# A change to a kernel

A Trainium2 kernel in raw Bass. Each change is traced through the code before it is run; then its result is given, and at the end why.

## The inputs

From the reference program:

~~~python
D_MODEL = 1024
BATCH = 1
SEQ = 2048
DEPTH = 1
CTX_LEN = 256
GRID_W = 64
RMS_EPS = 1e-6
ROPE_BASE = 10000.0
GDN_HEADS = 4
GDN_DK = 128
GDN_DV = 128
GDN_QK_W = GDN_HEADS * GDN_DK
GDN_V_W = GDN_HEADS * GDN_DV
CONV_W = 5
CHUNK = 64
N_DIR = 2
FNET_GROUPS = 4
FNET_GROUP_CH = 64
FNET_W = FNET_GROUPS * FNET_GROUP_CH
NA_HEADS = 4
NA_DH = 64
NA_W = NA_HEADS * NA_DH
WIN_R = 8
WIN_C = 16
N_BRANCH = 3
N_EXPERTS = 16
EC_CAPACITY_FACTOR = 2
D_EXPERT = 1024
IN_SPLITS = (GDN_QK_W, GDN_QK_W, GDN_V_W, GDN_V_W, N_DIR * GDN_HEADS, N_DIR * GDN_HEADS,
             FNET_W, NA_W, NA_W, NA_W, N_BRANCH * D_MODEL)
N_IN = sum(IN_SPLITS)
kernel_name = 'hybrid_gdn_fnet_natten_ec_moe_dit'
_drawn_inputs = setup_inputs
def setup_inputs(seed: int = 0) -> dict:
    key = jax.random.key(seed)
    ks = jax.random.split(key, 26)
    f32 = jnp.float32
    L, D = DEPTH, D_MODEL
    nrm = lambda k, shape, s: jax.random.normal(k, shape, f32) * s
    dt = jnp.exp(jax.random.uniform(ks[11], (L, N_DIR, GDN_HEADS), f32, math.log(1e-3), math.log(1e-1)))
    return {
        'x': nrm(ks[0], (BATCH, SEQ, D), 1.0),
        'c': nrm(ks[1], (BATCH, D), 1.0),
        'ctx': nrm(ks[2], (BATCH, CTX_LEN, D), 1.0),
        'c_ctx': nrm(ks[3], (D,), 1.0),
        'w_mod': nrm(ks[4], (L, D, 6 * D), 0.5 * D ** -0.5),
        'b_mod': nrm(ks[5], (L, 6 * D), 0.01),
        'norm1_w': 1.0 + nrm(ks[6], (L, D), 0.1),
        'norm2_w': 1.0 + nrm(ks[7], (L, D), 0.1),
        'w_in': nrm(ks[8], (L, D, N_IN), D ** -0.5),
        'conv_w': nrm(ks[9], (L, CONV_W, 2 * GDN_QK_W + GDN_V_W), CONV_W ** -0.5),
        'a_log': jnp.log(jax.random.uniform(ks[10], (L, N_DIR, GDN_HEADS), f32, 1.0, 16.0)),
        'dt_bias': dt + jnp.log(-jnp.expm1(-dt)),
        'gdn_norm_w': 1.0 + nrm(ks[12], (L, GDN_DV), 0.1),
        'na_qn_w': 1.0 + nrm(ks[13], (L, NA_DH), 0.1),
        'na_kn_w': 1.0 + nrm(ks[14], (L, NA_DH), 0.1),
        'na_rpb': nrm(ks[15], (L, NA_HEADS, 2 * WIN_R - 1, 2 * WIN_C - 1), 0.1),
        'w_br_a': nrm(ks[16], (L, GDN_V_W, D), GDN_V_W ** -0.5),
        'w_br_b': nrm(ks[17], (L, FNET_W, D), FNET_W ** -0.5),
        'w_br_c': nrm(ks[18], (L, NA_W, D), NA_W ** -0.5),
        'w_out': nrm(ks[19], (L, D, D), D ** -0.5),
        'w_router': nrm(ks[20], (L, D, N_EXPERTS), D ** -0.5),
        'w_e_gate': nrm(ks[21], (L, N_EXPERTS, D, D_EXPERT), D ** -0.5),
        'w_e_up': nrm(ks[22], (L, N_EXPERTS, D, D_EXPERT), D ** -0.5),
        'w_e_down': nrm(ks[23], (L, N_EXPERTS, D_EXPERT, D), D_EXPERT ** -0.5),
    }
def setup_inputs(seed=0):
    import zlib
    import numpy as np
    out = dict(_drawn_inputs(seed))
    spreads = {}
    factors = {'ctx': 4.319,
     'b_mod': 6.684,
     'norm2_w': 3.073,
     'a_log': 4.632,
     'gdn_norm_w': 5.456,
     'na_qn_w': 8.0,
     'na_kn_w': 8.0,
     'na_rpb': 8.0}
    for name, (base, spread) in spreads.items():
        noise = np.random.default_rng([zlib.crc32(name.encode()), seed]).standard_normal(out[name].shape)
        drawn = base * np.exp(spread * noise) if base else spread * noise
        out[name] = __import__('jax').numpy.asarray(drawn.astype(out[name].dtype))
    for name, factor in factors.items():
        out[name] = (out[name] * factor).astype(out[name].dtype)
    return out
~~~

## The kernel

This version passes the check below. Parts that the changes do not touch are left out, as marked.

~~~python
from collections import namedtuple
from contextlib import ExitStack
import numpy as np
import concourse.bass as bass
from concourse import mybir
F32 = mybir.dt.float32
U32 = mybir.dt.uint32
I32 = mybir.dt.int32
F32R = mybir.dt.float32r
ACT = mybir.ActivationFunctionType
ALU = mybir.AluOpType
AX_X = mybir.AxisListType.X
P = 128
D = 1024
KD = D // P
CTX = 256
SEQ = 2048
T = CTX + SEQ
NT = T // P
CT = CTX // P
LT = SEQ // P
POS = NT + CT
EPS = 1e-6
H = 4
# ... lines 25 to 36 left out
CAP = 2 * SEQ // E
# ... lines 38 to 65 left out
    def __init__(self, eng, sem, start=0):
        self.eng, self.sem, self.start, self.n = eng, sem, start, 0
# ... lines 68 to 102 left out
def delta_inputs(nc, g, consts, eps):
    with ExitStack() as c:
# ... lines 105 to 145 left out
        with nc.Block() as block:
# ... lines 147 to 466 left out
            def _(dve):
# ... lines 468 to 525 left out
                def window(new, one, two):
                    two = two if two and two[1] < 2 else None
# ... lines 528 to 536 left out
def mixer(nc, g):
# ... lines 538 to 561 left out
    def place(i, k):
        odd, hp = k // 2, k % 2
        r = 2 * i + odd
        if isinstance(i, int):
            rs = min(max(r - WR // 2, 0), ROWS - WR)
            shift = r - rs
            vi = (rs - rs % 2) // 2
            return r, rs, vi, rs % 2, WR - 1 - shift
        return r, r - WR // 2, i - WR // 4, odd, WR - 1 - WR // 2
# ... lines 571 to 588 left out
    with ExitStack() as c:
# ... lines 590 to 599 left out
        bank = psum(nc, c, "mix_ps", (P, 8, 512))
        sm = sems(nc, c, "mi", "wt blk blkc ev evc z0 z1 tok vcp acp sq sum root rec nrm v")
        sd = sems(nc, c, "de", "par ea ay beta own sum ex tr row st")
        sa = sems(nc, c, "at", "pad z rp sk bt0 qb sc cx add mx nm ex rc tp ptd pta o oe ot ote st0 st1")
# ... lines 604 to 640 left out
        with nc.Block() as block:
# ... lines 642 to 693 left out
            def _(pool):
# ... lines 695 to 714 left out
                pool.wait_ge(sm.nrm, NT)
                units(nc.gpsimd, body)
            @block.tensor
            def _(pe):
# ... lines 719 to 738 left out
                def decay_sums():
                    pe.wait_ge(sd.own, 27)
                    pe.wait_ge(sm.acp, NT)
# ... lines 742 to 773 left out
                def scores(i, k):
                    U, u = 4 * i + k, k % 2
                    _, rs, _, _, _ = place(i, k)
                    pe.wait_ge(sa.qb, U + 1)
                    wait(pe, sa.add, U - 1)
                    wait(pe, sa.cx, U - 1)
                    nc.tensor.matmul(loc[:, u, 0:LOC], qb[:, u], g.kn[:, k % 2, bass.ds(CTX + rs * GRID, LOC)], start=True, stop=True)
                    if early(i, k, 1):
                        pe.wait_ge(sf.m, 4 * CH)
                    nc.tensor.matmul(cx[:, u, 0:CTX], qb[:, u], g.kn[:, k % 2, 0:CTX], start=True, stop=True).then_inc(sa.sc, 1)
# ... lines 784 to 792 left out
                def values(i, k):
# ... lines 794 to 797 left out
                    wait(pe, sa.oe, U)
# ... lines 799 to 807 left out
                def turn_out(i, k):
                    U, u = 4 * i + k, k % 2
                    pe.wait_ge(sa.oe, U + 1)
# ... lines 811 to 866 left out
                pe.wait_ge(sm.root, NT)
# ... lines 868 to 872 left out
                pe.wait_ge(sm.nrm, NT)
# ... lines 874 to 876 left out
                pe.wait_ge(sm.vcp, NT)
# ... lines 878 to 889 left out
            def _(act):
# ... lines 891 to 903 left out
                def copy_channels(n):
                    act.wait_ge(sf.pa, n + 1)
                    a(ab[:, :, n].rearrange("p s (a x) -> p a s x", a=2),
                      pa[:, n % 2].rearrange("p (a s x) -> p a s x", a=2, s=2), ACT.Copy).then_inc(sf.ae, 1)
                def copy_row(j):
                    act.wait_ge(sf.rsum, j + 1)
                    a(flat_rows[:, j * 512:(j + 1) * 512], prow[:, j % 2], ACT.Copy).then_inc(sf.row, 1)
                def context(i, k):
# ... lines 912 to 914 left out
                    a(sb[:, u, LOC:KEYS], cx[:, u, 0:CTX], ACT.Copy).then_inc(sa.cx, 1)
# ... lines 916 to 921 left out
                def copy_pt(i, k):
# ... lines 923 to 925 left out
                    a(pt[:, u, KT // 2:KT], tp[:, 1, 0:KT // 2 * P].rearrange("p (n c) -> p n c", c=P), ACT.Copy).then_inc(sa.pta, 1)
                def out(i, k):
# ... lines 928 to 931 left out
                    a(ob[:, u], po[:, 0:P], ACT.Copy, scale=mx[:, u, 3:4]).then_inc(sa.oe, 1)
                def out_t(i, k):
# ... lines 934 to 936 left out
                    for e in range(2):
                        half = slice(e * DH, (e + 1) * DH)
                        a(oc[half, odd, hp], pot[half, half], ACT.Copy).then_inc(sa.ote, 1)
# ... lines 940 to 948 left out
                def copy_inner(q):
                    act.wait_ge(sf.py, q + 1)
                    wait(act, sf.pq, q - 1)
                    a(yf[:, q % 2], pa[:, q % 2], ACT.Copy).then_inc(sf.ye, 1)
# ... lines 953 to 956 left out
                for i in range(NT):
                    act.wait_ge(sm.tok, i + 1)
                    a(vb[:, i], ptok[:, i % 2, 0:2 * P], ACT.Copy).then_inc(sm.vcp, 1)
                    a(g.ab[:, i], ptok[:, i % 2, 2 * P:2 * P + 16], ACT.Copy).then_inc(sm.acp, 1)
                act.wait_ge(sm.acp, NT)
# ... lines 962 to 966 left out
                for n, (_, dst, ctx) in enumerate(REST, NZ):
                    for b in blocks(ctx):
                        if b == NL:
                            ctxs += 1
                            act.wait_ge(sm.blkc, ctxs)
                            a(dst[:, 0:CTX], ps[:, NL, 0:CTX], ACT.Copy).then_inc(sm.evc, 1)
                        else:
                            act.wait_ge(sm.blk, NL * n + b + 1)
                            t0 = LB[b][0] - (0 if ctx else CTX)
                            a(dst[:, t0:t0 + 512], ps[:, b], ACT.Copy).then_inc(sm.ev, 1)
# ... lines 977 to 984 left out
                        if (n, b) == (NZ + 1, 2):
                            act.wait_ge(sd.tr, 1)
                            a(erow, pdt.rearrange("p (d t) -> p d t", d=2), ACT.Copy).then_inc(sd.row, 1)
# ... lines 988 to 1013 left out
            def _(dve):
# ... lines 1015 to 1017 left out
                def decays():
                    own = Steps(dve, sd.own)
                    dve.wait_ge(sd.par, 32)
                    dve.wait_ge(sm.acp, NT)
# ... lines 1022 to 1052 left out
                    own.done(v.tensor_copy(gdf[:, :, NT:POS], gdf[:, :, 0:CT]))
                    dve.wait_ge(sd.beta, 1)
                    for d in range(2):
                        own.done(v.tensor_copy(g.beta[:, d, 0:NT], bet[:, :, d * H:(d + 1) * H]))
                    own.settle()
                    own.done(v.tensor_copy(g.beta[:, :, NT:POS], g.beta[:, :, 0:CT]))
# ... lines 1059 to 1077 left out
                def softmax(i, k):
                    U, u = 4 * i + k, k % 2
                    dr = place(i, k)[4]
# ... lines 1081 to 1089 left out
                def rest(i, k):
                    U, u = 4 * i + k, k % 2
                    dve.wait_ge(sa.ex, U + 1)
                    wait(dve, sa.oe, U - 1)
# ... lines 1094 to 1108 left out
                for i in range(NT):
# ... lines 1110 to 1126 left out
def delta_rule(nc, g):
    STEPS = NT
    LEVELS = range(1, N_LEV)
    NL = N_LEV - 1
    NV = NL - 1
# ... lines 1132 to 1137 stand in the diff
        def four(name, width=P):
            return [[sbuf(nc, c, f"{name}{d}{u}", [P, H, width]) for u in range(2)] for d in range(2)]
# ... lines 1140 to 1151 stand in the diff
        def heads(mask):
            return mask[:, None, :].broadcast_to([P, H, P])
# ... lines 1154 to 1162 left out
            return t[:].rearrange("p (a h) (b m) -> p a h b m", h=2, b=2)
# ... lines 1164 to 1176 stand in the diff
            def pos(d, n):
                return n if d == 0 else n * -1 + (POS - 1)
            def place(eng, d, n):
                return pos(d, n) if isinstance(n, int) else eng.snap(pos(d, n))
# ... lines 1181 to 1185 left out
            def _(sp):
# ... lines 1187 to 1195 left out
                    sp.dma_start(lvt[d][u][:], g.vt_d[at]).then_inc(sem, 16)
# ... lines 1197 to 1203 stand in the diff
                        if not isinstance(n, int) or n < STEPS - 2:
                            ahead = place(nc.sync, d, n + 2)
                            sem = (s[d].ld0, s[d].ld1)[u]
                            sp.wait_ge(s[d].qg, n + 1)
                            first_loads(d, ahead, u)
                            sp.wait_ge(s[d].kg, n + 1)
# ... lines 1210 to 1215 stand in the diff
                sp.wait_ge(g.tail.st, 32)
# ... lines 1217 to 1219 left out
                walk(nc.sync, step)
                for d in range(2):
                    store(d, STEPS - 1, pos(d, STEPS - 1), (STEPS - 1) % 2)
                for d in range(2):
                    sp.wait_ge(s[d].st0, 16 * STEPS // 2)
                    sp.wait_ge(s[d].st1, 16 * STEPS // 2)
                sp.wait_ge(sn.z, 16)
            @block.gpsimd
            def _(pool):
# ... lines 1229 to 1237 left out
                def renew(d, n, u):
                    q = s[d]
                    pool.wait_ge(q.vp, n + 1)
                    hold(pool, q.held)
                    copy(um[d][u][:], heads(g.ident)).then_inc(q.um, 1)
                def decays(d, n, u):
                    q = s[d]
                    at = place(nc.gpsimd, d, n)
                    loaded(pool, d, n, u)
                    wait(pool, q.dq, n)
                    tt(dec[d][:], gr[d][u][:], col(g.gsums, d, at), ALU.subtract).then_inc(q.df, 1)
                    pool.wait_ge(q.df, n + 1)
                    pool.wait_ge(q.bar, 1)
                    tt(dec[d][:], dec[d][:], heads(bar[:, d]), ALU.add).then_inc(q.cl, 1)
                def rates(d, n, u):
                    q = s[d]
                    at = place(nc.gpsimd, d, n)
                    pool.wait_ge(q.exp, n + 1)
                    wait(pool, q.mt, n)
                    tt(dq[d][:], dec[d][:], col(g.beta, d, at), ALU.mult).then_inc(q.dq, 1)
                def scale_keys(d, n, u):
                    q = s[d]
                    pool.wait_ge(q.eg, n + 1)
                    wait(pool, q.ks, n)
                    tt(ke[d][:], lk[d][u][:], gr[d][u][:], ALU.mult).then_inc(q.ke, 1)
                def scale(d, n, u):
                    q = s[d]
                    at = place(nc.gpsimd, d, n)
                    wait(pool, q.sup, n - 1)
                    hold(pool, q.held)
                    copy(el[d][u][:], gr[d][u][:, :, last_token(d):last_token(d) + 1]).then_inc(q.el, 1)
                    wait(pool, q.op, n)
# ... lines 1270 to 1281 stand in the diff
                    if old:
                        renew(0, n - 1, v)
                    scale_keys(0, n, u)
                    if new:
                        rates(0, n + 1, v)
                    scale(0, n, u)
                    if new:
                        decays(1, n + 1, v)
                    if old:
# ... lines 1291 to 1307 stand in the diff
                a = nc.scalar.activation
                def exponent(d, n, u):
                    act.wait_ge(s[d].cl, n + 1)
                    a(dec[d][:], dec[d][:], ACT.Exp).then_inc(s[d].exp, 1)
# ... lines 1312 to 1321 stand in the diff
                    act.wait_ge(q.t0, n + 1)
                    wait(act, q.pb, NL * (n - 1))
                    wait(act, q.z, 4)
                    for half, rows in enumerate(ROWS2):
                        a(near[d][u][rows], b_key[rows, :, half * HALF:(half + 1) * HALF], ACT.Copy).then_inc(q.me, 1)
                    rows = ROWS2[1 - d]
                    a(far[d][u][rows], b_key[rows, :, d * HALF:(d + 1) * HALF], ACT.Copy).then_inc(q.me, 1)
                def partial(d, n, lev):
# ... lines 1330 to 1332 left out
                    for h, rows in enumerate(ROWS2):
                        a(pm[d][rows, :, h], pairs(firsts[d])[rows, :, h], ACT.Copy).then_inc(q.pe, 1)
                def turned(d, n, u):
# ... lines 1336 to 1338 left out
                    for h in range(2):
                        for half in range(2):
                            a(blocks(tm[d][u])[ROWS2[h], :, half], by_head(b_val)[ROWS2[half], :, h, half], ACT.Copy).then_inc(q.t5e, 1)
                def values(d, n, u):
                    q = s[d]
                    act.wait_ge(q.vp, n + 1)
                    wait(act, q.su, n)
                    a(vn[d][:], b_val[:], ACT.Copy).then_inc(q.vn, 1)
                def output(d, n, u):
                    q = s[d]
                    act.wait_ge(q.op, n + 1)
                    wait(act, (q.st0, q.st1)[u], (n - u) * 8)
                    a(ob[d][u][:], b_out[:], ACT.Copy).then_inc(q.oe, 1)
                def split_high(i):
                    if i == 0:
                        act.wait_ge(sn.h, 16)
                    for k in range(SPLIT * i, SPLIT * (i + 1)):
                        a(g.hh[:, k], g.hb[:, k], ACT.Copy).then_inc(sn.hh, 1)
                    if i == 3:
                        act.wait_ge(sn.w, 16)
                        a(g.wh0, g.w0, ACT.Copy).then_inc(sn.wh, 1)
# ... lines 1360 to 1366 stand in the diff
                        values(0, n - 1, v)
                    both(n, 2)
                    if old:
                        output(0, n - 1, v)
                    if new:
                        row_decays(0, n + 1, v)
                        exponent(0, n + 1, v)
# ... lines 1374 to 1381 stand in the diff
                        matrix(0, n + 1, v)
                    partial(1, n, 5)
                    if old:
                        output(1, n - 1, v)
# ... lines 1386 to 1397 stand in the diff
                act.wait_ge(g.tail.st, 32)
                for d in range(2):
# ... lines 1400 to 1406 stand in the diff
                    output(d, STEPS - 1, 1)
            @block.tensor
            def _(pe):
# ... lines 1410 to 1419 left out
                def first(d, n, u, lev):
                    q = s[d]
                    if lev == 1:
                        pe.wait_ge(q.me, 3 * n + 3)
# ... lines 1424 to 1444 left out
                def turn_u(d, n, u):
                    q = s[d]
                    pe.wait_ge(q.vu, NL * n + NL - 1)
                    if d == 0:
                        wait(pe, s[1].vn, n)
# ... lines 1450 to 1452 left out
                def values(d, n, u, hs):
                    q = s[d]
                    if hs[0] == 0:
# ... lines 1456 to 1459 left out
                        else:
                            pe.wait_ge(s[0].vn, n + 1)
                    last = each(b_val, um[d][u], rb[d], hs)
                    if hs[-1] == H - 1:
                        last.then_inc(q.vp, 1)
# ... lines 1465 to 1470 left out
                def from_chunk(d, n, u, hs):
                    q = s[d]
                    if hs[0] == 0:
                        pe.wait_ge(q.vn, n + 1)
                        pe.wait_ge(q.qkv, n + 1)
                    for h in hs:
                        last = mm(b_out[:, h], vn[d][:, h], qk[d][u][:, h], start=False, stop=(h == H - 1))
                    if hs[-1] == H - 1:
                        last.then_inc(q.op, 1)
                def state(d, n, u, hs):
# ... lines 1481 to 1484 left out
                    last = each(b_state, kg[d], vn[d], hs)
                    if hs[-1] == H - 1:
                        last.then_inc(q.su, 1)
                def keys(d, n, u, hs):
                    q = s[d]
                    if hs[0] == 0:
                        loaded(pe, d, n, u)
                        wait(pe, s[1 - d].me, 3 * (n + d))
                    last = each(b_key, lk[d][u], lk[d][u], hs)
                    if hs[-1] == H - 1:
                        last.then_inc(q.kk, 1)
                def scores(d, n, u, hs):
                    q = s[d]
                    if hs[0] == 0:
                        wait(pe, q.oe, n - 1)
                        wait(pe, s[1 - d].qkr, n + d)
                    last = each(b_out, lk[d][u], lq[d][u], hs)
                    if hs[-1] == H - 1:
                        last.then_inc(q.qkp, 1)
                def known(d, n, u, hs):
                    q = s[d]
                    if hs[0] == 0:
                        pe.wait_ge(q.ke, n + 1)
                        pe.wait_ge(q.z, 1)
                        wait(pe, q.sup, n)
                        wait(pe, s[1 - d].r, n + d)
# ... lines 1511 to 1522 stand in the diff
                        values(0, n - 1, v, front)
                    first(1, n, u, 1)
# ... lines 1525 to 1532 stand in the diff
                        from_state(0, n - 1, v, back)
                    first(0, n, u, 2)
                    if old:
                        from_chunk(0, n - 1, v, front)
                    first(1, n, u, 2)
                    if old:
                        from_chunk(0, n - 1, v, back)
                    second(0, n, u, 2)
                    if old:
                        state(0, n - 1, v, front)
# ... lines 1543 to 1561 stand in the diff
                    first(1, n, u, 4)
# ... lines 1563 to 1570 stand in the diff
                        from_state(1, n - 1, v, back)
                    first(0, n, u, 5)
# ... lines 1573 to 1584 stand in the diff
                        state(1, n - 1, v, every)
# ... lines 1586 to 1603 stand in the diff
                        pe.wait_ge(s[0].oe, STEPS)
                    values(d, STEPS - 1, 1, every)
                    from_state(d, STEPS - 1, 1, every)
                    from_chunk(d, STEPS - 1, 1, every)
            @block.vector
            def _(dve):
# ... lines 1610 to 1617 left out
                def update(d, n, u, lev):
                    q = s[d]
                    dve.wait_ge(q.pc, NL * n + lev)
                    hold(dve, q.held)
                    v.copy_predicated(late(um[d][u][:], d, lev), late(mask(d, lev), d, lev),
                                      late_data(flat(seconds[d])[:, 0:H * HALF].rearrange("p (h i) -> p h i", h=H), lev)).then_inc(q.vu, 1)
                def turn_late(d, n, u, lev, h):
                    q = s[d]
                    dve.wait_ge(q.vu, NL * n + lev)
# ... lines 1627 to 1637 stand in the diff
                    dve.wait_ge(q.um, n + 1)
                    hold(dve, q.held)
                    v.copy_predicated(um[d][u][:], mask(d, 0), mt[d][:]).then_inc(q.u0, 1)
# ... lines 1641 to 1644 left out
                def rest(d, n, u):
                    q = s[d]
                    dve.wait_ge(q.ks, n + 1)
                    loaded(dve, d, n, u)
                    v.tensor_tensor(rb[d][:], lvt[d][u][:], b_state[:], ALU.subtract).then_inc(q.r, 1)
                def state(d, n, u):
                    q = s[d]
                    dve.wait_ge(q.su, n + 1)
# ... lines 1653 to 1656 left out
                    last.then_inc(q.sup, 1)
                def split_low(i):
                    for k in range(SPLIT * i, SPLIT * (i + 1)):
                        dve.wait_ge(sn.hh, k + 1)
                        v.tensor_tensor(g.hl[:, k], g.hb[:, k], g.hh[:, k], ALU.subtract)
# ... lines 1662 to 1668 stand in the diff
                        turn_late(0, n, u, lev, 0)
                        update(1, n, u, lev)
                        rest_of_turns(lev)
                    def rest_of_turns(lev):
                        turn_late(0, n, u, lev, 1)
                        for h in range(2):
                            turn_late(1, n, u, lev, h)
                    both(1)
                    both(2)
                    if old:
                        state(0, n - 1, w)
                    both(3)
# ... lines 1681 to 1687 stand in the diff
                    update(0, n, u, 5)
                    if new:
                        begin(0, n + 1, w)
                    update(1, n, u, 5)
                    if new:
                        begin_turns(0, n + 1, w)
# ... lines 1694 to 1700 stand in the diff
                        begin_turns(1, n + 1, w)
                    update(1, n, u, 6)
                    rest(1, n, u)
                    if isinstance(n, int) and n >= STEPS - 2:
                        for i in range(2):
                            split_low(2 * (n - STEPS + 2) + i)
# ... lines 1707 to 1713 stand in the diff
def late_data(t, lev):
    return t.rearrange("p h (q z) -> p h q z", z=1 << lev)
def wait(eng, sem, value):
    if not isinstance(value, int) or value > 0:
        eng.wait_ge(sem, value)
def merge(nc, g):
# ... lines 1720 to 1725 left out
    with ExitStack() as c:
# ... lines 1727 to 1740 left out
        s = sems(nc, c, "me", "cst ldo ldh w0 w1 w2 w3 wh wl hh hl oh ol osum sq sum root inv rec oa gate sig br prod add y y0 y1 held")
# ... lines 1742 to 1754 left out
        def blocks(eng, block):
            block(0, True)
            with eng.Fori(1, NBK - 1) as b:
                block(b, True)
            block(NBK - 1, False)
        def tiles(eng, b, more, tile):
            for u in range(2):
                tile(b * KD + u, u, u == 0, None, False)
            with eng.Fori(1, KD // 2 - 1) as jj:
# ... lines 1764 to 1767 left out
        with nc.Block() as block:
            @block.sync
            def _(sp):
# ... lines 1771 to 1776 left out
                with nc.sync.Fori(1, KD) as j:
                    load(j, nc.sync.snap(j + 0), range(NC))
                with nc.sync.Fori(1, NBK) as b:
                    with nc.sync.Fori(0, KD) as j:
                        load(b * KD + j, nc.sync.snap(j + 0), range(NC))
            @block.gpsimd
            def _(pool):
                def load_delta(b):
                    pos, t0 = b * BT + CT, b * 512
# ... lines 1786 to 1833 left out
            def _(pe):
# ... lines 1835 to 1843 left out
                def product(bank, n, rights, ks, split, b):
                    rh, rl = rights
                    for k in ks:
                        if split is not None:
                            pe.wait_ge(split, KD * b + (parts(b).index(k) if rh is oh else k) + 1)
# ... lines 1849 to 1879 left out
            def _(act):
# ... lines 1881 to 1896 left out
                def high_chunk(m, n):
                    act.wait_ge(s_w[n], 16 * m + (16 if n else 0))
                    a(wh[n], w[n], ACT.Copy).then_inc(s.wh, 1)
                def high_h(b):
                    act.wait_ge(s.ldh, 48 * b + 32)
                    for k in range(KD):
                        a(hh[:, k], hb[:, k], ACT.Copy).then_inc(s.hh, 1)
                def high_o(b):
                    act.wait_ge(s.oa, b + 1 + HEADS0)
                    for k in range(KD):
                        a(oh[:, k], ob[:, k], ACT.Copy).then_inc(s.oh, 1)
                def high_first(ks):
                    act.wait_ge(s.ldh, 32)
                    for k in ks:
                        if k < H:
                            act.wait_ge(s.oa, k + 1)
                        a(oh[:, k], ob[:, k], ACT.Copy).then_inc(s.oh, 1)
# ... lines 1914 to 2024 left out
def project_out(nc, g):
    with ExitStack() as c:
# ... lines 2027 to 2041 left out
        s = sems(nc, c, "po", "cst rt wh wl y0 y1 yh yl x0 x1 out half x1d ssq sr h2a h2 tr trc lg lgc st0 st1 held")
# ... lines 2043 to 2053 left out
        with nc.Block() as block:
# ... lines 2055 to 2088 left out
            def _(pe):
# ... lines 2090 to 2117 left out
                def step(t, u, more):
                    project(t, u, 0, first(t))
                    if not isinstance(t, int) or t > 1:
                        route(t - 2)
                    project(t, u, 1, False)
                    if not first(t):
                        turn(t - 1, 1 - u)
# ... lines 2125 to 2129 left out
            def _(act):
                a = nc.scalar.activation
                def high(t, u):
                    wait(act, s_ld[u], 8 * (t - u))
                    wait(act, s.out, 2 * t - 2)
                    a(yh[:, u], y[:, u], ACT.Copy).then_inc(s.yh, 1)
# ... lines 2136 to 2141 left out
                def logits(t):
                    at = t if isinstance(t, int) else nc.scalar.snap(t)
                    act.wait_ge(s.lg, t + 1)
                    a(g.logits[:, bass.ds(at, 1)].rearrange("p a e -> p (a e)"), pl[:, 0:E], ACT.Copy).then_inc(s.lgc, 1)
                def turned(t):
                    wait(act, s.lg, t)
                    for q in range(2):
                        act.wait_ge(s.tr, 2 * t + q + 1)
                        a(h2T[:, 4 * q:4 * q + 4], pt[q][:].rearrange("p (k t) -> p k t", k=4), ACT.Copy).then_inc(s.trc, 1)
                def step(t, u, more):
                    if first(t):
                        for k in range(KD):
                            a(wh[k], wo[k], ACT.Copy).then_inc(s.wh, 1)
                        high(t + 1, 1 - u)
                        return
                    spread(t - 1, 1 - u)
                    if more:
                        high(t + 1, 1 - u)
                    if not isinstance(t, int) or t > 1:
                        logits(t - 2)
                    turned(t - 1)
# ... lines 2163 to 2169 left out
            def _(dve):
# ... lines 2171 to 2190 left out
                def step(t, u, more):
                    if not first(t):
                        residual(t - 1, 1 - u)
                    if first(t):
                        for k in range(KD):
                            dve.wait_ge(s.wh, k + 1)
                            v.tensor_tensor(wl[k], wo[k], wh[k], ALU.subtract).then_inc(s.wl, 1)
                        low(t + 1, 1 - u)
                        dve.wait_ge(s.cst, 16)
                    else:
                        norm(t - 1, 1 - u)
                        if more:
                            low(t + 1, 1 - u)
# ... lines 2204 to 2207 left out
def choose(nc, g):
# ... lines 2209 to 2213 left out
    with ExitStack() as c:
# ... lines 2215 to 2235 left out
        same_e, earlier, block, fold, spread, his, los, toks = (
            tab[:, at:at + n] for at, n in ((K_SAME, P), (K_PRE, P), (K_BLK, P), (K_FOLD, HE), (K_SPR, SUB), (K_HI, SUB), (K_LO, SUB), (K_TOK, LT)))
        s = sems(nc, c, "ch", "tab high own ex aff tr trc acc cnt cut tally lim sum off slot turned lohi hi lo st wt pick keep wide end mg")
        with nc.Block() as blk:
# ... lines 2240 to 2256 left out
            def _(act):
# ... lines 2258 to 2264 left out
                for q, (h, j0) in enumerate(QS):
                    act.wait_ge(s.lo, q + 1)
                    for j in range(j0, j0 + HT // 2):
                        nc.scalar.activation(named[:, h, j].rearrange("p u x -> p (u x)"), at_lo[:, h, j * E:(j + 1) * E].rearrange("p e l -> p (e l)"),
                                             ACT.Copy, scale=toks[:, 2 * j + h:2 * j + h + 1]).then_inc(s.wt, 1)
            @blk.tensor
            def _(pe):
# ... lines 2272 to 2299 left out
                last.then_inc(s.end, 1)
            @blk.vector
            def _(dve):
# ... lines 2303 to 2371 left out
                dve.wait_ge(s.end, 1)
# ... lines 2373 to 2375 left out
def experts(nc, g):
    HALF = CAP // P
    TURN = 5
    with ExitStack() as c:
# ... lines 2380 to 2387 left out
        sg, su = (sbuf(nc, c, n, [P, 2, CAP]) for n in ("sge", "sue"))
# ... lines 2389 to 2391 left out
        py = [[psum(nc, c, f"ey{a}{n}") for n in range(2)] for a in range(HALF)]
        s = sems(nc, c, "ex", "pick weight ga0 ga1 tr xh xl used front wh wl gsum usum sig hid hh hl yb sc0 sc1 held")
        s_w = list(g.ew[0:RAW])
        s_ga, s_sc = [s.ga0, s.ga1], [s.sc0, s.sc1]
        with nc.Block() as block:
# ... lines 2397 to 2498 left out
            def _(act):
                def high_rows(e, u):
                    for a in range(HALF):
                        for q in range(2):
                            act.wait_ge(s.tr, 4 * e + 2 * a + q + 1)
                            nc.scalar.activation(xh[:, u, 4 * q:4 * q + 4, a * P:(a + 1) * P],
                                                 py[a][q][:].rearrange("p (k t) -> p k t", k=4), ACT.Copy).then_inc(s.xh, 1)
                def high_chunk(e, n):
# ... lines 2507 to 2509 left out
                    nc.scalar.activation(wh[:, n % CUT], w[:, n % RAW], ACT.Copy).then_inc(s.wh, 1)
                def expert(e, u, last_one):
                    for f in range(NF):
# ... lines 2513 to 2516 left out
                        nc.scalar.activation(hh[:, f], hid[:, f % 2], ACT.Copy).then_inc(s.hh, 1)
# ... lines 2518 to 2531 left out
            def _(dve):
# ... lines 2533 to 2553 left out
                def expert(i, u, last_one):
                    e = 2 * i + u
                    for f in range(NF):
# ... lines 2557 to 2559 left out
                        v.tensor_reduce(su[:, f % 2], pu[f % 2][:].rearrange("p (a t) -> p t a", a=2), AX_X, ALU.add).then_inc(s.usum, 1)
# ... lines 2561 to 2564 left out
                        v.tensor_tensor(hid[:, f % 2], sg[:, f % 2], su[:, f % 2], ALU.mult).then_inc(s.hid, 1)
# ... lines 2566 to 2612 left out
        before, after = (l <= m, l > m) if d == 0 else (l >= m, l < m)
        at = C_DIR + d * N_DIRT * P
# ... lines 2615 to 2646 left out
    first = (i[:, None] // nf) % 2 == 0
# ... lines 2648 to 2663 left out
    first = np.concatenate([gate, up], axis=2).reshape(E, 2 * FE // P, P, D)
    return np.concatenate([first, down], axis=1)
def layouts(i):
# ... lines 2667 to 2674 left out
    q, k, v, z, a, b, u, qn, kn, vn, gr = part
    wm, bm = i["w_mod"][0], i["b_mod"][0]
    out = {
# ... lines 2678 to 2687 left out
        "w_tok": np.concatenate([vn, a, b], axis=1).reshape(KD, P, -1).transpose(1, 0, 2),
# ... lines 2689 to 2706 left out
SCRATCH = {
# ... lines 2708 to 2710 left out
    "q_d": (POS, P, H, P), "k_d": (POS, P, H, P), "kt_d": (POS, P, H, P), "vt_d": (POS, P, H, P),
# ... lines 2712 to 2716 left out
    "yb_d": (2 * P, SEQ),
# ... lines 2718 to 2723 stand in the diff
        consts = sbuf(nc, c, "consts_sb", [P, C_W])
# ... lines 2725 to 2731 left out
        g.beta, g.gsums, g.esb = (sbuf(nc, c, n, [P, 2, POS, H])[:] for n in ("beta", "gsums", "esb"))
        g.ab = sbuf(nc, c, "ab", [P, NT, 16])[:]
# ... lines 2734 to 2782 left out
~~~

## The check

Each version is built for the chip and then run in the instruction-level simulator with its race detector on. The run must end, and the outputs must be finite and agree with the reference within bounds. A version can fail by a data race, a semaphore race, a deadlock, NaN or inf, wrong values, a read of memory that it has not written, or a refusal by the build. The simulator fills memory that was never written with NaN and refuses most reads of bytes that still belong to an earlier tile.

## Change 1, to the kernel above

~~~diff
--- before.py
+++ after.py
@@ -1132,6 +1132,9 @@
     LOADS = 5 * 16
     HALF = P // 2
     ROWS2 = [slice(0, HALF), slice(HALF, P)]
+    PLAIN, KEPT, READ = range(3)
+    MEET = (NT + CT) // 2
+    STORED = MEET - CT
     with ExitStack() as c:
         def two(name, dt=F32):
             return [sbuf(nc, c, f"{name}{d}", [P, H, P], dt) for d in range(2)]
@@ -1140,12 +1143,14 @@
         lq, lk, lkt, lvt, gr, um, ob, qk = map(four, ("lq", "lk", "lkt", "lvt", "gr", "um", "ob", "qk"))
         el, near, far, tm = four("el", 1), four("near", HALF), four("far", HALF), four("tm", HALF)
         dec, vn, qr, dq, mt, qg, ke, kg, rb, st = map(two, ("dec", "vn", "qr", "dq", "mt", "qg", "ke", "kgd", "rb", "st"))
+        kkb = two("kkb")
         pm = [sbuf(nc, c, f"pm{d}", [P, 2, 2, HALF]) for d in range(2)]
         bar = sbuf(nc, c, "bar", [P, 2, P])
         firsts, seconds = ([psum(nc, c, f"dr_{n}{d}", (P, H, P)) for d in range(2)] for n in ("first", "second"))
         b_val, b_out, b_key, b_state = (psum(nc, c, f"dr_{n}", (P, H, P)) for n in ("val", "out", "key", "state"))
         names = ("ld0 ld1 df cl exp eg dq kk mt qkp qkr qkv t0 me u0 vt pb pe pc vu t5 t5e um ke el kg qg "
-                 "ks r vp vn op su sup oe st0 st1 z bar held").split()
+                 "ks r vp vn op su sup oe st0 st1 z bar held "
+                 "kc kst qst kld qld").split()
         s = [sems(nc, c, f"dr{d}", " ".join(names)) for d in range(2)]
         sn = sems(nc, c, "dn", "h z w hh wh")
         SPLIT = KD // 4
@@ -1164,13 +1169,18 @@
         def late(t, d, lev):
             return t.rearrange("p h (q s z) -> p h q s z", s=2, z=1 << lev)[:, :, :, 1 - d]
         def walk(eng, step):
-            for n in range(2):
-                step(n, n, n > 0, True)
-            with eng.Fori(1, STEPS // 2 - 1) as i:
-                for u in range(2):
-                    step(2 * i + u, u, True, True)
-            for n in range(STEPS - 2, STEPS):
-                step(n, n % 2, True, n < STEPS - 1)
+            def pairs_of_steps(first, end, way, was_read):
+                with eng.Fori(first, end) as i:
+                    for u in range(2):
+                        step(2 * i + u, u, True, True, way, was_read)
+            step(0, 0, False, True, PLAIN, False)
+            step(1, 1, True, True, KEPT, False)
+            pairs_of_steps(1, MEET // 2 - 1, KEPT, False)
+            step(MEET - 2, 0, True, True, KEPT, False)
+            step(MEET - 1, 1, True, True, READ, False)
+            pairs_of_steps(MEET // 2, STEPS // 2 - 1, READ, True)
+            step(STEPS - 2, 0, True, True, READ, True)
+            step(STEPS - 1, 1, True, False, PLAIN, True)
         def loaded(eng, d, n, u):
             eng.wait_ge((s[d].ld0, s[d].ld1)[u], (n - u) * (LOADS // 2) + LOADS)
         with nc.Block() as block:
@@ -1197,7 +1207,26 @@
                 def store(d, n, at, u):
                     sp.wait_ge(s[d].oe, n + 1)
                     sp.dma_start(g.o_d[d, at], ob[d][u][:]).then_inc((s[d].st0, s[d].st1)[u], 16)
-                def step(n, u, old, new):
+                def keep_products(d, n):
+                    at = place(nc.sync, d, n)
+                    sp.wait_ge(s[d].kc, n - CT + 1)
+                    sp.dma_start(g.kk_d[at], kkb[d][:]).then_inc(s[d].kst, 16)
+                    sp.wait_ge(s[d].qkr, n + 1)
+                    sp.dma_start(g.qk_d[at], qr[d][:]).then_inc(s[d].qst, 16)
+                def read_products(d, n):
+                    at = place(nc.sync, d, n)
+                    sp.wait_ge(s[d].mt, n)
+                    sp.dma_start(kkb[d][:], g.kk_d[at]).then_inc(s[d].kld, 16)
+                    sp.wait_ge(s[d].qkv, n)
+                    sp.dma_start(qr[d][:], g.qk_d[at]).then_inc(s[d].qld, 16)
+                def step(n, u, old, new, way, was_read):
+                    if way == READ and not was_read:
+                        for d in range(2):
+                            sp.wait_ge(s[d].kst, 16 * STORED)
+                            sp.wait_ge(s[d].qst, 16 * STORED)
+                    if way == READ:
+                        for d in range(2):
+                            read_products(d, n + 1)
                     for d in range(2):
                         if old:
                             store(d, n - 1, place(nc.sync, d, n - 1), 1 - u)
@@ -1210,6 +1239,8 @@
                             sp.dma_start(lkt[d][u][:], g.kt_d[ahead]).then_inc(sem, 16)
                             sp.wait_ge(s[d].r, n + 1)
                             sp.dma_start(lvt[d][u][:], g.vt_d[ahead]).then_inc(sem, 16)
+                        if way == KEPT:
+                            keep_products(d, n + 1)
                 for u in range(2):
                     for d in range(2):
                         load(d, pos(d, u), u)
@@ -1270,12 +1301,15 @@
                     tt(qg[d][:], lq[d][u][:], gr[d][u][:], ALU.mult).then_inc(q.qg, 1)
                     wait(pool, q.su, n)
                     tt(kg[d][:], lkt[d][u][:], col(g.esb, d, at), ALU.mult).then_inc(q.kg, 1)
-                def scores(d, n, u):
-                    q = s[d]
-                    pool.wait_ge(q.qkr, n + 1)
+                def scores(d, n, u, way):
+                    q = s[d]
+                    if way == READ:
+                        pool.wait_ge(q.qld, (n - MEET + 1) * 16)
+                    else:
+                        pool.wait_ge(q.qkr, n + 1)
                     pool.wait_ge(q.dq, n + 1)
                     tt(qk[d][u][:], qr[d][:], dq[d][:], ALU.mult).then_inc(q.qkv, 1)
-                def step(n, u, old, new):
+                def step(n, u, old, new, way, was_read):
                     v = 1 - u
                     if new:
                         decays(0, n + 1, v)
@@ -1291,17 +1325,17 @@
                         renew(1, n - 1, v)
                     scale_keys(1, n, u)
                     if new:
-                        scores(0, n + 1, v)
+                        scores(0, n + 1, v, way)
                         rates(1, n + 1, v)
                     scale(1, n, u)
                     if new:
-                        scores(1, n + 1, v)
+                        scores(1, n + 1, v, way)
                 for d in range(2):
                     decays(d, 0, 0)
                 for d in range(2):
                     rates(d, 0, 0)
                 for d in range(2):
-                    scores(d, 0, 0)
+                    scores(d, 0, 0, PLAIN)
                 walk(nc.gpsimd, step)
             @block.scalar
             def _(act):
@@ -1312,10 +1346,17 @@
                 def row_decays(d, n, u):
                     act.wait_ge(s[d].df, n + 1)
                     a(gr[d][u][:], gr[d][u][:], ACT.Exp).then_inc(s[d].eg, 1)
-                def raw_scores(d, n, u):
+                def copy_keys(d, n):
+                    q = s[d]
+                    act.wait_ge(q.kk, n + 1)
+                    wait(act, q.kst, (n - CT) * 16)
+                    a(kkb[d][:], b_key[:], ACT.Copy).then_inc(q.kc, 1)
+                def raw_scores(d, n, u, way):
                     q = s[d]
                     act.wait_ge(q.qkp, n + 1)
                     wait(act, q.qkv, n)
+                    if way == KEPT:
+                        wait(act, q.qst, (n - CT) * 16)
                     a(qr[d][:], b_out[:], ACT.Copy).then_inc(q.qkr, 1)
                 def matrix(d, n, u):
                     q = s[d]
@@ -1360,7 +1401,7 @@
                 def both(n, lev):
                     for d in range(2):
                         partial(d, n, lev)
-                def step(n, u, old, new):
+                def step(n, u, old, new, way, was_read):
                     v = 1 - u
                     both(n, 1)
                     if old:
@@ -1374,8 +1415,10 @@
                     both(n, 3)
                     if old:
                         values(1, n - 1, v)
-                    if new:
-                        raw_scores(0, n + 1, v)
+                    if way == KEPT:
+                        copy_keys(0, n + 1)
+                    if new and way != READ:
+                        raw_scores(0, n + 1, v, way)
                     both(n, 4)
                     partial(0, n, 5)
                     if new:
@@ -1386,12 +1429,15 @@
                     if new:
                         row_decays(1, n + 1, v)
                         exponent(1, n + 1, v)
+                    if way == KEPT:
+                        copy_keys(1, n + 1)
                     for d in range(2):
                         partial(d, n, 6)
                         turned(d, n, u)
                     if new:
                         matrix(1, n + 1, v)
-                        raw_scores(1, n + 1, v)
+                    if new and way != READ:
+                        raw_scores(1, n + 1, v, way)
                     if isinstance(n, int) and n >= STEPS - 2:
                         for i in range(2):
                             split_high(2 * (n - STEPS + 2) + i)
@@ -1400,7 +1446,7 @@
                     row_decays(d, 0, 0)
                     exponent(d, 0, 0)
                     matrix(d, 0, 0)
-                    raw_scores(d, 0, 0)
+                    raw_scores(d, 0, 0, PLAIN)
                 walk(nc.scalar, step)
                 for d in range(2):
                     values(d, STEPS - 1, 1)
@@ -1511,12 +1557,16 @@
                     last = each(b_state, ke[d], st[d], hs)
                     if hs[-1] == H - 1:
                         last.then_inc(q.ks, 1)
-                def turn_m(d, n, u):
+                def turn_m(d, n, u, way):
                     q = s[d]
                     pe.wait_ge(q.mt, n + 1)
+                    if way == KEPT:
+                        pe.wait_ge(q.kc, n - CT + 1)
+                    if way == READ:
+                        pe.wait_ge(s[1 - d].me, (n + d) * 3)
                     turn(b_key, mt[d]).then_inc(q.t0, 1)
                 front, back = (0, 1), (2, 3)
-                def step(n, u, old, new):
+                def step(n, u, old, new, way, was_read):
                     v = 1 - u
                     first(0, n, u, 1)
                     if old:
@@ -1525,8 +1575,11 @@
                     if old:
                         values(0, n - 1, v, back)
                     second(0, n, u, 1)
+                    if was_read:
+                        pe.wait_ge(s[1].oe, n - 1)
+                    elif old:
+                        pe.wait_ge(s[1].qkr, n + 1)
                     if old:
-                        pe.wait_ge(s[1].qkr, n + 1)
                         from_state(0, n - 1, v, front)
                     second(1, n, u, 1)
                     if old:
@@ -1543,19 +1596,19 @@
                     second(1, n, u, 2)
                     if old:
                         state(0, n - 1, v, back)
-                    if new:
+                    if new and way != READ:
                         keys(0, n + 1, v, front)
                     first(0, n, u, 3)
-                    if new:
+                    if new and way != READ:
                         keys(0, n + 1, v, back)
                     first(1, n, u, 3)
                     if old:
                         values(1, n - 1, v, every)
                     second(0, n, u, 3)
-                    if new:
+                    if new and way != READ:
                         scores(0, n + 1, v, front)
                     second(1, n, u, 3)
-                    if new:
+                    if new and way != READ:
                         scores(0, n + 1, v, back)
                     first(0, n, u, 4)
                     known(0, n, u, front)
@@ -1563,8 +1616,10 @@
                     known(0, n, u, back)
                     second(0, n, u, 4)
                     if old:
-                        if new:
+                        if new and way != READ:
                             pe.wait_ge(s[0].qkr, n + 2)
+                        else:
+                            pe.wait_ge(s[0].oe, n)
                         from_state(1, n - 1, v, front)
                     second(1, n, u, 4)
                     if old:
@@ -1573,12 +1628,12 @@
                     if old:
                         from_chunk(1, n - 1, v, front)
                     if new:
-                        turn_m(0, n + 1, v)
+                        turn_m(0, n + 1, v, way)
                     first(1, n, u, 5)
                     if old:
                         from_chunk(1, n - 1, v, back)
                     second(0, n, u, 5)
-                    if new:
+                    if new and way != READ:
                         keys(1, n + 1, v, every)
                     second(1, n, u, 5)
                     if old:
@@ -1586,18 +1641,18 @@
                     first(0, n, u, 6)
                     turn_u(0, n, u)
                     first(1, n, u, 6)
-                    if new:
+                    if new and way != READ:
                         scores(1, n + 1, v, every)
                     turn_u(1, n, u)
                     second(0, n, u, 6)
                     if new:
-                        turn_m(1, n + 1, v)
+                        turn_m(1, n + 1, v, way)
                     known(1, n, u, every)
                     second(1, n, u, 6)
                 for d in range(2):
                     keys(d, 0, 0, every)
                     scores(d, 0, 0, every)
-                    turn_m(d, 0, 0)
+                    turn_m(d, 0, 0, PLAIN)
                 walk(nc.tensor, step)
                 for d in range(2):
                     if d == 1:
@@ -1627,11 +1682,15 @@
                     last = turn_blocks(d, u, (h,))
                     if h == 1:
                         last.then_inc(q.vt, 1)
-                def matrix(d, n, u):
+                def matrix(d, n, u, way):
                     q = s[d]
                     dve.wait_ge(q.dq, n + 1)
-                    dve.wait_ge(q.kk, n + 1)
-                    v.scalar_tensor_tensor(mt[d][:], dq[d][:], -1.0, b_key[:], ALU.mult, ALU.mult).then_inc(q.mt, 1)
+                    if way == READ:
+                        dve.wait_ge(q.kld, (n - MEET + 1) * 16)
+                        v.scalar_tensor_tensor(mt[d][:], dq[d][:], -1.0, kkb[d][:], ALU.mult, ALU.mult).then_inc(q.mt, 1)
+                    else:
+                        dve.wait_ge(q.kk, n + 1)
+                        v.scalar_tensor_tensor(mt[d][:], dq[d][:], -1.0, b_key[:], ALU.mult, ALU.mult).then_inc(q.mt, 1)
                 def begin(d, n, u):
                     q = s[d]
                     dve.wait_ge(q.mt, n + 1)
@@ -1662,7 +1721,7 @@
                     if i == 3:
                         dve.wait_ge(sn.wh, 1)
                         v.tensor_tensor(g.wl0, g.w0, g.wh0, ALU.subtract)
-                def step(n, u, old, new):
+                def step(n, u, old, new, way, was_read):
                     w = 1 - u
                     def both(lev):
                         update(0, n, u, lev)
@@ -1681,7 +1740,7 @@
                     update(0, n, u, 4)
                     turn_late(0, n, u, 4, 0)
                     if new:
-                        matrix(0, n + 1, w)
+                        matrix(0, n + 1, w, way)
                     update(1, n, u, 4)
                     rest_of_turns(4)
                     rest(0, n, u)
@@ -1694,7 +1753,7 @@
                     if old:
                         state(1, n - 1, w)
                     if new:
-                        matrix(1, n + 1, w)
+                        matrix(1, n + 1, w, way)
                         begin(1, n + 1, w)
                     update(0, n, u, 6)
                     if new:
@@ -1707,7 +1766,7 @@
                 for d in range(2):
                     v.tensor_scalar(bar[:, d], g.dirt(d, 0), -1.0, -NEG, ALU.add, ALU.mult).then_inc(s[d].bar, 1)
                 for d in range(2):
-                    matrix(d, 0, 0)
+                    matrix(d, 0, 0, PLAIN)
                     begin(d, 0, 0)
                     begin_turns(d, 0, 0)
                 walk(nc.vector, step)
@@ -2718,6 +2777,7 @@
     "y_d": (P, KD, SEQ),
     "o_d": (2, POS, P, H, P),
     "gc_d": (2, POS, H, P),
+    "kk_d": (POS, P, H, P), "qk_d": (POS, P, H, P),
 }
 def program(nc, g, stages=99):
     with ExitStack() as c:
~~~

### Trace

1. Diff in order.
- Constants: `NT = 18`, `CT = 2`, `POS = 20`, `STEPS = 18`, so `MEET = 10` and `STORED = 8`.
- New SBUF `kkb[0..1]`, 2 KiB per partition each. New semaphores `kc kst qst kld qld` per direction.
- `walk` passes `way` and `was_read`.
- SP: `keep_products` and `read_products` use DRAM `kk_d`, `qk_d`, and SBUF `kkb`, `qr`.
- Pool: `scores` waits on `qld` under READ.
- ACT: `copy_keys` moves PSUM `b_key` to `kkb`; `raw_scores` adds a `qst` wait and is skipped under READ.
- PE: `keys` and `scores` are skipped under READ; waits before `turn_m` and `from_state` change.
- DVE: `matrix` takes `kkb` under READ.
- `SCRATCH` gains two tensors of `k_d`'s shape.

2. Walk by hand. Step 0 is PLAIN, step 1 KEPT, i=1..3 gives steps 2..7 KEPT, step 8 KEPT, step 9 READ. Then i=5..7 gives 10..15 READ, step 16 READ, step 17 with no new product. All 18 steps occur once with `u = n % 2`. KEPT products are 2..9 and READ products are 10..17.

3. Does each READ position have a stored product? `pos(0,n)=n` and `pos(1,n)=19-n`. Direction 0 stores 2..9 and direction 1 stores 17..10. Direction 0 reads 10..17, direction 1 reads 9..2. Every read row was written by the other direction. The raw products `lk·lk` and `lk·lq` carry no direction; mask and decay enter later through `dq`. Before the first read SP waits `kst` and `qst` for 16·8 = 128 in both directions. Eight stores each give exactly 128.

4. `kkb` reuse.
- KEPT product 2: `copy_keys` waits `kst` at 0, skipped, and makes `kc`=1; SP waits `kc`≥1.
- Product 9: ACT waits `kst`≥112 and makes `kc`=8; SP waits 8. One store is in flight at a time, so a count of 16 cannot be met by mixed DMAs.
- READ product 10: SP waits `mt`≥10, so matrices 0..9 are finished; the load makes `kld`=16 and DVE waits (10-10+1)·16 = 16.
- Product 17: SP waits `mt`≥17, DVE waits `kld`≥128. One load is in flight. Closed.

5. `qr` reuse. ACT's write of product n waits `qkv`≥n and, when KEPT, `qst`≥(n-2)·16. SP's load of product 10 waits `qkv`≥10, after Pool read product 9, and the old store reads are covered by `qst`≥128. Pool waits `qld`≥16 for product 10 and 128 for product 17. ACT never writes `qr` again. Closed.

6. `b_key` on PE. Under KEPT, `turn_m` overwrites the key product after `mt` and `kc` both say it was read, and `keys` has a `me` wait. Under READ, `turn_m(0,10)` waits `s[1].me`≥30, that is matrices 0..9 of direction 1, and `turn_m(1,10)` waits `s[0].me`≥33, that is direction 0 through 10. Each is three increments per matrix, matching the three ACT copies. Closed.

7. `b_out` on PE.
- Step 9: `was_read` is false, so `s[1].qkr`≥10; products 0..9 supply exactly 10. `from_state(1,8)` waits `s[0].oe`≥9, outputs 0..8.
- Step 10: `from_state(0,9)` waits `s[1].oe`≥9, outputs 0..8, the last user of the bank.
- Step 17: waits are 16 and, through the `else`, 17. `output(0,16)` stands in ACT's step 17 after level 2, while PE asks after level 4. No later `qkr` wait exceeds 10.

8. Can SP's new order stop the machine? Step n under READ first waits `mt`≥n+1 and `qkv`≥n+1, both made in step n-1 by DVE and Pool. Its load is issued before SP waits on `qg`, `kg` and `r` of step n, so those engines are not starved. Under KEPT, `copy_keys(1,n+1)` waits for the store of product n, issued in SP's step n-1 behind `r` and `kg` counts of step n-1. On ACT that copy also needs `keys(1,n+1)`, which waits `s[0].me`; `matrix(0,n+1)` stands earlier on ACT. `output(1,n-1)` before it needs `from_chunk(1,n-1,back)`, which PE issues before `keys(1,n+1)`. No cycle appears.

9. New PSUM sharing: may ACT's `copy_keys` and DVE's `matrix` read `b_key` together? The Trainium skill's PSUM page counts a ScalarE read with a VectorE read of one bank and quadrant as a collision.
For d=0, `copy_keys(0,n+1)` stands before `both(n,4)` on ACT; its copies feed `second(0,n,4)`, whose result `update(0,n,4)` awaits before `matrix(0,n+1)` on DVE. The skill gives ACT a strict FIFO, so the two are separated at least by that chain.
For d=1, `copy_keys(1,n+1)` follows `exponent(1,n+1)`. `matrix(1,n+1)` waits `dq` (after `exp`), `kk`, and through `state(1,n-1)` on `su`. None of these is an increment made by or after `copy_keys(1)`. The chain to `su` passes `second(1,n,5)`, which needs `partial(1,n,5)`, issued before the copy. So the two reads are unordered.
They are reads only: no datum changes under either, and both finish before `turn_m` writes. A happens-before race on data therefore does not arise. A detector that also refuses read against read would object here; the printed code does not settle which.

10. Operands. DVE's READ form has `dq` and `kkb`, both SBUF at partition 0, the same quadrant. ACT writes fp32 SBUF from PSUM. DMAs touch SBUF and DRAM only, through dim 0. `qk_d` and `kk_d` rows are [P,H,P], equal to the tiles. Waits use `n` as an expression with integer multiplies and additions, the form `(n - u) * 8` already has. Ten more semaphores bring this stage to 95, though semaphores held elsewhere are not all printed. `kkb` adds 4 KiB per partition; the total cannot be formed. SP's extra `snap` values per loop body are a small register risk.

11. Forecast: values, counts and progress close. The riskiest new access is the PSUM read of `b_key` by `copy_keys(1,n+1)` beside DVE's read. Its later overwrite is closed by `pe.wait_ge(q.kc, n - CT + 1)`, but read against read stays open. A bank-conflict report is the main alternative, with a space or register refusal behind it. The version is expected to pass.

Verdict before the run: it passes the check (chance of passing: 70 in 100).

### Result

The version failed with a data race.

~~~text
PsumBankConflict: PSUM bank conflict (core 0): DVE READ(dr_key) and the earlier Activation READ(dr_key) both use PSUM bank 6, partitions 0-31, and nothing orders them: the earlier instruction is Activation instruction #851 and engine DVE is only synchronized with Activation instructions through #850.
Prior Instruction I-6779 : ACT Activation wait:S[dr1_kk]>=3 out=[dt.float32@sb_kkb1_set:[[512, 128], [1, 512]]] in=[dt.float32@dr_key_set:[[512, 128], [1, 512]], 0, 1, 0] func=ActivationFunctionType.Copy  update:S[dr1_kc]++1
Current Instruction I-10192 : DVE TensorScalarPtr wait:S[dr1_kk]>=3 out=[dt.float32@sb_mt1_set:[[512, 128], [1, 512]]] in=[dt.float32@sb_dq1_set:[[512, 128], [1, 512]], -1, dt.float32@dr_key_set:[[512, 128], [1, 512]]] op0=AluOpType.mult reverse0=False op1=AluOpType.mult reverse1=False apply_transpose=False is_tensor_scalar_addr=False is_scalar_tensor_tensor=True is_tensor_tensor_scan=False negate_second_output=False  update:S[dr1_mt]++1
~~~

## Trying a fix

Step 9 found this fault for d=1: `dr1_kk` at 3 is product 2, whose `copy_keys` is Activation instruction #851, while DVE knows Activation only through #850. Both read bank 6. A repair can order `matrix` after `copy_keys` in every KEPT step, and `kc` already counts those copies.

~~~diff
--- before.py
+++ after.py
@@ -1691,4 +1691,6 @@
                     else:
                         dve.wait_ge(q.kk, n + 1)
+                        if way == KEPT:
+                            dve.wait_ge(q.kc, n - CT + 1)
                         v.scalar_tensor_tensor(mt[d][:], dq[d][:], -1.0, b_key[:], ALU.mult, ALU.mult).then_inc(q.mt, 1)
                 def begin(d, n, u):
~~~

For products 2 to 9 the wait asks for 1 to 8, so both directions' vector reads follow the copies. Before `copy_keys(1,n+1)`, ACT needs no DVE result that stands behind `matrix(1,n+1)`, and the store it awaits was issued in SP's previous step, so no cycle should arise. The next `kc` increment follows the stored product and later `keys`. The remaining risk is a fault in the READ half, since the message stopped the run at product 2. Chance of passing: 84 in 100.

The patched version passed the check.

The pass confirms that `kc` orders the two readers and that the READ half, which the first run never reached, holds in the simulator; the patched version was not run on a chip. It cures the fault and keeps the whole change. It gives up only the overlap of direction 1's `matrix` with its `copy_keys`, which was the fault itself. For direction 0 the chain in step 9 already gave the order, so no run shows that its wait is needed. That chain, and the try's argument that no cycle arises, pass through waits of `partial` and `second` that are among the left-out lines. No other printed place needs the repair.

## Why change 1 failed

The deciding rule, in the message and on the Trainium skill's PSUM page, is that two engines may not use one bank and quadrant unordered, reads included. Before the change DVE alone read the key product; ACT's `matrix` reads of `b_key` waited for `t0`.

A chip would be harmed if the reads overlapped: the page measured ScalarE-read with VectorE-read raising `PSUM_COLLISION` on 20 of 20 executes, with readers mostly getting wrong data.

The trace in hindsight. Step 9 found the exact pair and showed it unordered, then went wrong: "They are reads only: no datum changes under either". It assumed that only changed data counts. The PSUM page it had just cited makes read against read a collision, so the finding was complete before the run. Not knowing what the detector refuses was no ground to expect a pass.

Step 11 repeated the slip by ranking the report as an alternative to a pass. Step 6 checked `turn_m`'s write after both reads, which is right but says nothing of the two reads against each other.

Steps 3, 4, 5, 7 and 8 hold, and the patched version's pass bears them out in the simulator. Step 9's ordering for direction 0 fits the message, which names only direction 1.

To carry over. When a change gives a PSUM bank a reader on a second engine, look for a wait, or a chain of waits, ordering the two readers with each other, not only each of them against the next write; unordered reads of one bank and quadrant by two engines are a fault.
